# Weight-chunk split lookahead in the first layer's prologue

A Trainium2 kernel in Tile, reviewed for correctness before it was run.

## The reference

~~~python
import jax, jax.numpy as jnp
from jax import lax
import numpy as np
D_MODEL = 1024
BATCH = 1
SEQ = 256
DEPTH = 2
PLE_DIM = 256
N_BRANCHES = 3
POOL_WINDOWS = (2, 4, 8, 16)
POOL_GROUPS = 4
POOL_WIDTH = D_MODEL
POOL_GROUP_DIM = POOL_WIDTH // POOL_GROUPS
ATTN_GROUPS = ((128, 1), (512, 4), (2048, 16))
ATTN_HEADS_PER_GROUP = 4
ATTN_HEADS = ATTN_HEADS_PER_GROUP * len(ATTN_GROUPS)
ATTN_HEAD_DIM = 128
ATTN_WIDTH = ATTN_HEADS * ATTN_HEAD_DIM
ATTN_OUT_WIDTH = ATTN_HEADS_PER_GROUP * ATTN_HEAD_DIM
ALIBI_MAX_BIAS = 8.0
NEG_INF = -1e30
HGRN_HEADS = 8
HGRN_HEAD_DIM = 128
HGRN_WIDTH = HGRN_HEADS * HGRN_HEAD_DIM
HGRN_CHUNK = 32
FFN_HIDDEN = ((8 * D_MODEL + 3 * 256 - 1) // (3 * 256)) * 256
IN_SIZES = (POOL_WIDTH, ATTN_WIDTH, ATTN_WIDTH, ATTN_WIDTH,
            HGRN_WIDTH, HGRN_WIDTH, HGRN_WIDTH, HGRN_WIDTH, HGRN_WIDTH,
            N_BRANCHES * D_MODEL)
IN_WIDTH = sum(IN_SIZES)
DEEPNORM_ALPHA = (2 * DEPTH) ** 0.25
DEEPNORM_BETA = (8 * DEPTH) ** -0.25
LN_EPS = 1e-5
RMS_EPS = 1e-6
kernel_name = "hybrid_pool_dilattn_hgrn2_encoder"
def layer_norm(x, g, b):
    xf = x.astype(jnp.float32)
    mu = jnp.mean(xf, axis=-1, keepdims=True)
    var = jnp.mean(jnp.square(xf - mu), axis=-1, keepdims=True)
    y = (xf - mu) * lax.rsqrt(var + LN_EPS)
    return (y * g.astype(jnp.float32) + b.astype(jnp.float32)).astype(x.dtype)
def multiscale_pool(a, pool_w, pool_scale):
    B, S, _ = a.shape
    af = a.astype(jnp.float32).reshape(B, S, POOL_GROUPS, POOL_GROUP_DIM)
    csum = jnp.concatenate([jnp.zeros_like(af[:, :1]), jnp.cumsum(af, axis=1)], axis=1)
    pos = jnp.arange(S, dtype=jnp.int32)[:, None]
    half = jnp.asarray(POOL_WINDOWS, jnp.int32)[None, :] // 2
    lo = jnp.clip(pos - half, 0, S)
    hi = jnp.clip(pos + half, 0, S)
    grp = jnp.arange(POOL_GROUPS, dtype=jnp.int32)[None, :]
    wsum = csum[:, hi, grp] - csum[:, lo, grp]
    count = (hi - lo).astype(jnp.float32)[None, :, :, None]
    mixed = wsum / count - af
    y = jnp.einsum('bsgc,gcd->bsgd', mixed, pool_w.astype(jnp.float32))
    return (y.reshape(B, S, POOL_WIDTH) * pool_scale.astype(jnp.float32)).astype(a.dtype)
def dilated_band_attention(q, k, v, dilation, side, slopes):
    B, S, H, Dh = q.shape
    L = S // dilation
    nb = -(-L // side)
    Lp = nb * side
    def to_sub(t):
        return t.astype(jnp.float32).reshape(B, L, dilation, H, Dh).transpose(0, 2, 3, 1, 4)
    qs = jnp.pad(to_sub(q), ((0, 0), (0, 0), (0, 0), (0, Lp - L), (0, 0)))
    kv_pad = ((0, 0), (0, 0), (0, 0), (side, Lp - L + side), (0, 0))
    ks = jnp.pad(to_sub(k), kv_pad)
    vs = jnp.pad(to_sub(v), kv_pad)
    qb = qs.reshape(B, dilation, H, nb, side, Dh)
    def windows(t):
        tb = t.reshape(B, dilation, H, nb + 2, side, Dh)
        return jnp.concatenate([tb[:, :, :, :-2], tb[:, :, :, 1:-1], tb[:, :, :, 2:]], axis=4)
    kw, vw = windows(ks), windows(vs)
    scores = jnp.einsum('brhnqe,brhnke->brhnqk', qb, kw) * (Dh ** -0.5)
    r = jnp.arange(side, dtype=jnp.int32)[:, None]
    c = jnp.arange(3 * side, dtype=jnp.int32)[None, :]
    off = c - side - r
    kj = jnp.arange(nb, dtype=jnp.int32)[:, None, None] * side - side + c[None]
    valid = (jnp.abs(off)[None] <= side) & (kj >= 0) & (kj < L)
    dist = (jnp.abs(off) * dilation).astype(jnp.float32)
    bias = -slopes.astype(jnp.float32)[:, None, None, None] * dist[None, None]
    scores = jnp.where(valid, scores + bias, NEG_INF)
    lse = jax.nn.logsumexp(scores, axis=-1)
    probs = jnp.exp(scores - lse[..., None])
    o = jnp.einsum('brhnqk,brhnke->brhnqe', probs, vw)
    o = o.reshape(B, dilation, H, Lp, Dh)[:, :, :, :L].transpose(0, 3, 1, 2, 4).reshape(B, S, H, Dh)
    lse = lse.reshape(B, dilation, H, Lp)[..., :L].transpose(0, 3, 1, 2).reshape(B, S, H)
    return o, lse
def dilated_attention_mixer(q_raw, k_raw, v_raw):
    B, S, _ = q_raw.shape
    shp = (B, S, ATTN_HEADS, ATTN_HEAD_DIM)
    q, k, v = q_raw.reshape(shp), k_raw.reshape(shp), v_raw.reshape(shp)
    slopes = 2.0 ** (-ALIBI_MAX_BIAS * jnp.arange(1, ATTN_HEADS + 1, dtype=jnp.float32) / ATTN_HEADS)
    outs, lses = [], []
    for g, (window, dilation) in enumerate(ATTN_GROUPS):
        sl = slice(g * ATTN_HEADS_PER_GROUP, (g + 1) * ATTN_HEADS_PER_GROUP)
        o, l = dilated_band_attention(q[:, :, sl], k[:, :, sl], v[:, :, sl],
                                      dilation, window // (2 * dilation), slopes[sl])
        outs.append(o)
        lses.append(l)
    w = jax.nn.softmax(jnp.stack(lses, axis=0), axis=0)
    o = jnp.sum(w[..., None] * jnp.stack(outs, axis=0), axis=0)
    return o.reshape(B, S, ATTN_OUT_WIDTH).astype(q_raw.dtype)
def hgrn2_scan(q, k, v, log_f):
    B, S, H, Dk = q.shape
    Dv = v.shape[-1]
    C = HGRN_CHUNK
    N = S // C
    def chunks(t):
        return t.reshape(B, N, C, H, t.shape[-1]).transpose(1, 0, 3, 2, 4)
    qc, kc, vc, fc = chunks(q), chunks(k), chunks(v), chunks(log_f)
    b = jnp.cumsum(fc, axis=3)
    b_end = b[:, :, :, -1:]
    qe = qc * jnp.exp(b)
    kd = kc * jnp.exp(b_end - b)
    att = jnp.einsum('nbhte,nbhse->nbhts', qe, kc * jnp.exp(-b))
    lower = jnp.tril(jnp.ones((C, C), dtype=bool))
    o_intra = jnp.einsum('nbhts,nbhsv->nbhtv', jnp.where(lower, att, 0.0), vc)
    decay = jnp.exp(b_end[:, :, :, 0])
    def step(state, xs):
        qe_n, kd_n, v_n, decay_n = xs
        o_n = jnp.einsum('bhte,bhev->bhtv', qe_n, state)
        state = decay_n[..., None] * state + jnp.einsum('bhse,bhsv->bhev', kd_n, v_n)
        return state, o_n
    init = jnp.zeros((B, H, Dk, Dv), jnp.float32)
    _, o_inter = lax.scan(step, init, (qe, kd, vc, decay))
    o = o_intra + o_inter
    return o.transpose(1, 0, 3, 2, 4).reshape(B, S, H, Dv)
def hgrn2_bidirectional(q_raw, i_raw, f_fwd_raw, f_bwd_raw, g_raw, lb_fwd, lb_bwd, norm_w):
    B, S, _ = q_raw.shape
    def heads(t):
        return t.astype(jnp.float32).reshape(B, S, HGRN_HEADS, HGRN_HEAD_DIM)
    q = jax.nn.silu(heads(q_raw))
    v = heads(i_raw)
    def forget(raw, lb):
        lb = lb.reshape(HGRN_HEADS, HGRN_HEAD_DIM)
        z = heads(raw)
        f = lb + (1.0 - lb) * jax.nn.sigmoid(z)
        return (1.0 - lb) * jax.nn.sigmoid(-z), jnp.log(f)
    k_f, logf_f = forget(f_fwd_raw, lb_fwd)
    k_b, logf_b = forget(f_bwd_raw, lb_bwd)
    flip = lambda t: jnp.flip(t, axis=1)
    o = hgrn2_scan(q, k_f, v, logf_f) + flip(hgrn2_scan(flip(q), flip(k_b), flip(v), flip(logf_b)))
    o = o * lax.rsqrt(jnp.mean(jnp.square(o), axis=-1, keepdims=True) + RMS_EPS)
    o = o * norm_w.astype(jnp.float32).reshape(HGRN_HEADS, HGRN_HEAD_DIM) * jax.nn.silu(heads(g_raw))
    return o.reshape(B, S, HGRN_WIDTH).astype(q_raw.dtype)
def setup_inputs(seed: int = 0) -> dict:
    key = jax.random.key(seed)
    ks = jax.random.split(key, 20)
    f32 = jnp.float32
    def dense(k, shape, fan_in, scale=1.0):
        return jax.random.normal(k, shape, f32) * (scale * fan_in ** -0.5)
    def gain(k, shape):
        return 1.0 + 0.02 * jax.random.normal(k, shape, f32)
    def small(k, shape):
        return 0.02 * jax.random.normal(k, shape, f32)
    return {
        "x": jax.random.normal(ks[0], (BATCH, SEQ, D_MODEL), f32),
        "p": jax.random.normal(ks[1], (DEPTH, BATCH, SEQ, PLE_DIM), f32),
        "w_in": dense(ks[2], (DEPTH, D_MODEL, IN_WIDTH), D_MODEL),
        "pool_w": dense(ks[3], (DEPTH, POOL_GROUPS, POOL_GROUP_DIM, POOL_GROUP_DIM), POOL_GROUP_DIM),
        "pool_scale": gain(ks[4], (DEPTH, POOL_WIDTH)),
        "w_branch_a": dense(ks[5], (DEPTH, POOL_WIDTH, D_MODEL), POOL_WIDTH),
        "w_branch_b": dense(ks[6], (DEPTH, ATTN_OUT_WIDTH, D_MODEL), ATTN_OUT_WIDTH),
        "w_branch_c": dense(ks[7], (DEPTH, HGRN_WIDTH, D_MODEL), HGRN_WIDTH),
        "hgrn_lb_logits": 0.5 * jax.random.normal(ks[8], (DEPTH, 2 * HGRN_WIDTH), f32),
        "hgrn_norm_w": gain(ks[9], (DEPTH, HGRN_WIDTH)),
        "w_out": dense(ks[10], (DEPTH, D_MODEL, D_MODEL), D_MODEL, DEEPNORM_BETA),
        "ln1_g": gain(ks[11], (DEPTH, D_MODEL)),
        "ln1_b": small(ks[12], (DEPTH, D_MODEL)),
        "w_ffn_gate": dense(ks[13], (DEPTH, D_MODEL, FFN_HIDDEN), D_MODEL),
        "w_ffn_up": dense(ks[14], (DEPTH, D_MODEL, FFN_HIDDEN), D_MODEL),
        "w_ffn_down": dense(ks[15], (DEPTH, FFN_HIDDEN, D_MODEL), FFN_HIDDEN, DEEPNORM_BETA),
        "w_ple_proj": dense(ks[16], (DEPTH, PLE_DIM, D_MODEL), PLE_DIM, DEEPNORM_BETA),
        "w_ple_gate": dense(ks[17], (DEPTH, D_MODEL, D_MODEL), D_MODEL),
        "ln2_g": gain(ks[18], (DEPTH, D_MODEL)),
        "ln2_b": small(ks[19], (DEPTH, D_MODEL)),
    }
def reference(x, p, w_in, pool_w, pool_scale, w_branch_a, w_branch_b, w_branch_c,
              hgrn_lb_logits, hgrn_norm_w, w_out, ln1_g, ln1_b, w_ffn_gate, w_ffn_up,
              w_ffn_down, w_ple_proj, w_ple_gate, ln2_g, ln2_b):
    B, S, _ = x.shape
    lb = jnp.cumsum(jax.nn.softmax(hgrn_lb_logits.astype(jnp.float32), axis=0), axis=0)
    lb = lb - lb[:1]
    splits = np.cumsum(IN_SIZES)[:-1].tolist()
    for i in range(DEPTH):
        proj = jnp.einsum('bsd,de->bse', x, w_in[i])
        (a_in, q_att, k_att, v_att, q_h, i_h, ff_h, fb_h, g_h, gate_raw) = jnp.split(proj, splits, axis=-1)
        y_a = jnp.einsum('bsc,cd->bsd', multiscale_pool(a_in, pool_w[i], pool_scale[i]), w_branch_a[i])
        y_b = jnp.einsum('bsc,cd->bsd', dilated_attention_mixer(q_att, k_att, v_att), w_branch_b[i])
        y_c = jnp.einsum('bsc,cd->bsd',
                         hgrn2_bidirectional(q_h, i_h, ff_h, fb_h, g_h,
                                             lb[i, :HGRN_WIDTH], lb[i, HGRN_WIDTH:], hgrn_norm_w[i]),
                         w_branch_c[i])
        gates = jax.nn.sigmoid(gate_raw.astype(jnp.float32)).reshape(B, S, N_BRANCHES, D_MODEL)
        merged = (gates[:, :, 0] * y_a + gates[:, :, 1] * y_b + gates[:, :, 2] * y_c).astype(x.dtype)
        mix = jnp.einsum('bsd,de->bse', merged, w_out[i])
        x1 = layer_norm(DEEPNORM_ALPHA * x + mix, ln1_g[i], ln1_b[i])
        hidden = jax.nn.silu(jnp.einsum('bsd,df->bsf', x1, w_ffn_gate[i])) * jnp.einsum('bsd,df->bsf', x1, w_ffn_up[i])
        ffn = jnp.einsum('bsf,fd->bsd', hidden, w_ffn_down[i])
        ple = jnp.einsum('bsc,cd->bsd', p[i], w_ple_proj[i]) * jax.nn.sigmoid(jnp.einsum('bsd,de->bse', x1, w_ple_gate[i]))
        x = layer_norm(DEEPNORM_ALPHA * x1 + ffn + ple, ln2_g[i], ln2_b[i])
    return x
_drawn_inputs = setup_inputs
def setup_inputs(seed=0):
    import zlib
    import numpy as np
    out = dict(_drawn_inputs(seed))
    spreads = {}
    factors = {'pool_scale': 8.0, 'hgrn_lb_logits': 8.0, 'hgrn_norm_w': 8.0}
    for name, (base, spread) in spreads.items():
        noise = np.random.default_rng([zlib.crc32(name.encode()), seed]).standard_normal(out[name].shape)
        drawn = base * np.exp(spread * noise) if base else spread * noise
        out[name] = __import__('jax').numpy.asarray(drawn.astype(out[name].dtype))
    for name, factor in factors.items():
        out[name] = (out[name] * factor).astype(out[name].dtype)
    return out
~~~

## The kernel before

This version passed the check below.

Parts that the change does not touch are left out, as marked.

~~~python
from contextlib import ExitStack
import concourse.bass as bass
import concourse.tile as tile
from concourse import mybir
from concourse.masks import make_identity
from concourse._compat import with_exitstack
F32 = mybir.dt.float32
F32R = mybir.dt.float32r
I32 = mybir.dt.int32
AF = mybir.ActivationFunctionType
ALU = mybir.AluOpType
AX = mybir.AxisListType
P = 128
D = 1024
S = 256
KD = D // P
DEPTH = 2
ALPHA = (2 * DEPTH) ** 0.25
LN_EPS = 1e-5
RMS_EPS = 1e-6
FFN = 2816
NF = FFN // P
HEADS = 12
DH_SCALE = 128.0 ** -0.5
C_A, C_QA, C_KA, C_VA, C_QH, C_IH, C_FF, C_FB, C_GH, C_GATE = (
    0, 1024, 2560, 4096, 5632, 6656, 7680, 8704, 9728, 10752)
K_DIST = 0
K_MASK = K_DIST + 1024
K_TRIF = K_MASK + 544
K_TRIB = K_TRIF + 64
K_EDGE = K_TRIB + 64
K_END = K_EDGE + 4 * 16
# ... lines 33 to 66 left out
def trunk(ctx: ExitStack, tc: tile.TileContext, x, p, w_in, pool_w, pool_scale, w_branch_a,
# ... lines 68 to 70 left out
    V, A, PE, G = nc.vector, nc.scalar, nc.tensor, nc.gpsimd
    ctx.enter_context(tc.manual_schedule(engines={
        mybir.EngineType.Activation, mybir.EngineType.DVE, mybir.EngineType.PE}))
    cst = ctx.enter_context(tc.tile_pool(name="cst", bufs=1))
    sl = ctx.enter_context(tc.tile_pool(name="sl", bufs=1))
    wp = ctx.enter_context(tc.tile_pool(name="wp", bufs=3))
    tp = ctx.enter_context(tc.tile_pool(name="tp", bufs=1))
    sm = ctx.enter_context(tc.tile_pool(name="sm", bufs=4))
    psg = ctx.enter_context(tc.tile_pool(name="psg", bufs=4, space=bass.MemoryType.PSUM))
    pst = ctx.enter_context(tc.tile_pool(name="pst", bufs=4, space=bass.MemoryType.PSUM))
    def slot(tag, shape, dt=F32):
        return sl.tile(shape, dt, tag=tag, name=tag)
    def work(shape, dt=F32):
        return tp.tile(shape, dt, tag="w", bufs=7, name="w")
    ring = []
    def misc(shape, dt=F32, done=True):
        ring.append(done)
        return tp.tile(shape, dt, tag="m", bufs=4, name="m")
    def pair():
# ... lines 90 to 92 left out
        return len(ring) - 2, [tp.tile([P, 512], F32, tag="m", bufs=4, name="m") for _ in range(2)]
    def unpair(i):
        ring[i] = ring[i + 1] = True
    def half2k(shape, dt=F32):
        return tp.tile(shape, dt, tag="h", bufs=10, name="h")
    def small(shape, tag):
        return sm.tile(shape, F32, tag=tag, name=tag)
    def gbank():
        return psg.tile([P, 512], F32, tag="g", name="g")
    def tbank():
        return pst.tile([P, 512], F32, tag="t", name="t")
    def f(ap):
        return ap.bitcast(F32)
    ident = cst.tile([P, P], F32, name="ident")
# ... lines 107 to 160 left out
    NCH = len(chunks)
    raw, split = {}, {}
    pos = {"dma": 0, "split": 0, "use": 0}
    def dma_begin():
        i = pos["dma"]
        src, k = chunks[i]
        t = wp.tile([P, k, 2048 // k], F32, tag="raw", name="raw")
# ... lines 168 to 174 left out
    def split_begin():
# ... lines 176 to 178 left out
        hi = wp.tile([P, k, 2048 // k], F32R, tag="whi", name="whi")
        lo = wp.tile([P, k, 2048 // k], F32R, tag="wlo", name="wlo")
# ... lines 181 to 190 left out
    def flush():
        if late:
            late.pop()()
    def split_chunk():
        flush()
        if pos["split"] < NCH:
# ... lines 197 to 269 left out
    def step_end(then=None, budget=3000, banks=1, need=0, keep=2):
# ... lines 271 to 273 left out
        while pend:
# ... lines 275 to 280 left out
            fn()
        split_chunk()
    def mm3(ps, a, b, first, last):
        (ah, al), (bh, bl) = a, b
# ... lines 285 to 399 left out
    def hgrn_task(l, hp, q, ff, kf, fb, kb, vt, gt, oh, ol):
        F, B = attF, attB
# ... lines 402 to 411 left out
        for d in range(2):
# ... lines 413 to 429 left out
            QI, KI = work([P, 512]), work([P, 512])
# ... lines 431 to 444 left out
            QL = work([P, 2, 5, 64])
            KL = None
            qb = range(1, 4) if fwd else range(0, 3)
            kb_ = range(0, 3) if fwd else range(1, 4)
            for L, blks, src, intra, own, far, fac in (
                    (QL, qb, q, QI, e, la, Ct), (KL, kb_, kt, KI, la, e, Rt)):
                if L is None:
                    L = KL = work([P, 2, 5, 64])
# ... lines 453 to 551 left out
        free(1)
        yield None
        yield from banks_for(1)
        pt = tbank()
        for h in range(2):
            hs = slice((2 * hp + h) * P, (2 * hp + h + 1) * P)
            for t in range(2):
                PE.transpose(pt[:, h * S + t * P:h * S + (t + 1) * P], gt[:, t, hs], ident)
        for h in range(2):
            k = 2 * hp + h
            nw = vec[:, 16 + 8 * l + k:17 + 8 * l + k]
            split_to(oh[:, k, :], ol[:, k, :], pt[:, h * S:(h + 1) * S], nw)
            if h == 1:
                free(1)
            yield 400
    def attn_task(j, qs, ks, va, vb, ob):
        hh = j % 2
        sj = slope(j)
        js = slice(j * P, (j + 1) * P)
        yield None
        sc_ring, scs = yield from pair()
        yield from banks_for(2)
        pss = []
        for t in range(2):
            ts_ = slice(hh * S + t * P, hh * S + (t + 1) * P)
            ps = tbank()
            PE.matmul(ps[:, 0:256], lhsT=qs[0][:, ts_], rhs=ks[0][:, hh * S:(hh + 1) * S], start=True, stop=True)
            PE.matmul(ps[:, 256:384], lhsT=qs[1][:, ts_], rhs=ks[1][:, ts_], start=True, stop=True)
            PE.matmul(ps[:, 384:512], lhsT=qs[2][:, ts_], rhs=ks[2][:, ts_], start=True, stop=True)
            pss.append(ps)
        scored[0] += 1
        if scored[0] % 2 == 0:
            held[0] -= 6
        parts = []
        for t, ps in enumerate(pss):
            sc = scs[t]
            mx = small([P, 1], "mx")
            V.tensor_tensor_reduce(out=sc, in0=ps, in1=kc[:, K_DIST + 512 * t:K_DIST + 512 * t + 512],
                                   scale=sj, scalar=-3.0e38, op0=ALU.subtract, op1=ALU.max, accum_out=mx)
            nm = small([P, 1], "nm")
            V.tensor_scalar(out=nm, in0=mx, scalar1=-1.0, scalar2=None, op0=ALU.mult)
            den = small([P, 1], "den")
            A.activation(out=sc, in_=sc, func=AF.Exp, bias=nm, accum_out=den)
            free(1)
            parts.append((sc, den))
            yield 900
        for sc, den in parts:
            rd = small([P, 1], "rd")
            V.reciprocal(out=rd, in_=den)
            V.tensor_scalar(out=sc, in0=sc, scalar1=rd, scalar2=None, op0=ALU.mult)
            yield 500
        pts = []
        for sc, den in parts:
            yield None
            yield from banks_for(1)
            pp = tbank()
            for i in range(4):
                PE.transpose(pp[:, i * P:(i + 1) * P], sc[:, i * P:(i + 1) * P], ident)
            A.activation(out=sc, in_=pp, func=AF.Copy)
            free(1)
            pts.append(sc)
        yield None
        yield from banks_for(1)
        po = tbank()
        for t, pt in enumerate(pts):
            o = po[:, t * P:(t + 1) * P]
            PE.matmul(o, lhsT=va[:, 0, js], rhs=pt[:, 0:P], start=True, stop=False)
            PE.matmul(o, lhsT=va[:, 1, js], rhs=pt[:, P:2 * P], start=False, stop=False)
            PE.matmul(o, lhsT=va[:, t, 512 + j * P:512 + (j + 1) * P], rhs=pt[:, 2 * P:3 * P], start=False, stop=False)
            PE.matmul(o, lhsT=vb[:, t, js], rhs=pt[:, 3 * P:4 * P], start=False, stop=True)
        unpair(sc_ring)
        src = po[:, 0:S].rearrange("p (r i) -> p r i", r=2)
        def nat(a):
            return a.rearrange("p (i r) -> p r i", r=2)
        split_to(nat(ob[:, 0, j, :]), nat(ob[:, 1, j, :]), src)
        free(1)
        yield 400
    def pool_task(l, g, a, mix):
        while busy or scored[0] < 4 * l + 4:
            yield None
        busy.append(g)
        w = 2 << g
        h = w // 2
        cur = a
        lo = 0
        n = 272
        for s in range(g + 1):
            nxt = work([P, 2, 272])
            sh = 1 if s == 0 else 1 << (s - 1)
            l2 = lo + sh
            r2 = n if s == 0 else n - sh
            right = 0 if s == 0 else sh
            V.tensor_tensor(out=nxt[:, :, l2:r2], in0=cur[:, :, l2 - sh:r2 - sh],
                            in1=cur[:, :, l2 + right:r2 + right], op=ALU.add)
            cur, lo, n = nxt, l2, r2
            yield 620
        ed = kc[:, K_EDGE + 16 * g:K_EDGE + 16 * g + 16]
        V.tensor_tensor(out=cur[:, :, 8:8 + h], in0=cur[:, :, 8:8 + h],
                        in1=ed[:, None, 0:h].to_broadcast([P, 2, h]), op=ALU.mult)
        if h > 1:
            V.tensor_tensor(out=cur[:, :, 265 - h:264], in0=cur[:, :, 265 - h:264],
                            in1=ed[:, None, 8:7 + h].to_broadcast([P, 2, h - 1]), op=ALU.mult)
        V.scalar_tensor_tensor(out=a[:, :, 8:264], in0=cur[:, :, 8:264], scalar=1.0 / w, in1=a[:, :, 8:264],
                               op0=ALU.mult, op1=ALU.subtract)
        busy.clear()
        yield 850
        while held[0] + 2 > 10:
            yield None
        held[0] += 2
        mh, ml = half2k([P, 2, S], F32R), half2k([P, 2, S], F32R)
        split_to(mh, ml, a[:, :, 8:264])
        held[0] -= 1
        mix[g] = (mh, ml)
        yield 600
    xx = slot("xx", [P, KD, 2, S], F32R)
    xh, xl = xx[:, :, 0, :], xx[:, :, 1, :]
    load_x(0, 0)
    _, load0 = dma_begin()
    load0(slice(0, 1))
    load_x(1, 0)
    for k in range(1, 4):
        load0(slice(k, k + 1))
    load_x(0, 1)
    _, load1 = dma_begin()
    load1(slice(0, 1))
    load_x(1, 1)
    load1(slice(1, 2))
    load1(slice(2, 4))
    dma_chunk()
    kc = cst.tile([P, K_END], F32, name="kc")
    vec = cst.tile([P, 64], F32, name="vec")
    lb = cst.tile([P, 16], F32, name="lb")
    omlb = cst.tile([P, 16], F32, name="omlb")
    mhalf = cst.tile([P, 1], F32, name="mhalf")
    attF = cst.tile([P, 4, 64], F32, name="attF")
    attB = cst.tile([P, 4, 64], F32, name="attB")
    def load_constants():
        nc.sync.dma_start(out=kc, in_=consts)
        rows = tp.tile([64, P], F32, tag="h", bufs=10, name="rows")
        for i, src in enumerate((pool_scale, hgrn_norm_w)):
            nc.sync.dma_start(out=rows[16 * i:16 * i + 16, :], in_=src.rearrange("l (k p) -> (l k) p", p=P))
        nc.sync.dma_start(out=rows[32:64, :], in_=hgrn_lb_logits.rearrange("l (k p) -> (l k) p", p=P))
        psc = tbank()
        PE.transpose(psc[:, 0:64], rows, ident[0:64, 0:64])
        V.tensor_copy(out=vec, in_=psc[:, 0:64])
        lbm = cst.tile([P, 16], F32, name="lbm")
        lbe = cst.tile([P, 2, 16], F32, name="lbe")
        lbd = cst.tile([P, 16], F32, name="lbd")
        V.memset(mhalf, -0.5)
        V.tensor_tensor(out=lbm, in0=vec[:, 32:48], in1=vec[:, 48:64], op=ALU.max)
        for l in range(2):
            V.tensor_tensor(out=lbe[:, l, :], in0=vec[:, 32 + 16 * l:48 + 16 * l], in1=lbm, op=ALU.subtract)
        A.activation(out=lbe, in_=lbe, func=AF.Exp)
        V.tensor_tensor(out=lbd, in0=lbe[:, 0, :], in1=lbe[:, 1, :], op=ALU.add)
        V.reciprocal(out=lbd, in_=lbd)
        for l in range(2):
            V.tensor_tensor(out=lbe[:, l, :], in0=lbe[:, l, :], in1=lbd, op=ALU.mult)
        V.tensor_tensor(out=lb, in0=lbe[:, 0, :], in1=lbe[:, 1, :], op=ALU.add)
        V.tensor_tensor(out=lb, in0=lb, in1=lbe[:, 0, :], op=ALU.subtract)
        V.tensor_scalar(out=omlb, in0=lb, scalar1=-1.0, scalar2=1.0, op0=ALU.mult, op1=ALU.add)
        G.memset(attF, 0.0)
        G.memset(attB, 0.0)
    for l in range(DEPTH):
        vt = slot("s4", [P, 2, D])
        gt = slot("s5", [P, 2, D])
        def ev(hf, t, ps):
            A.activation(out=vt[:, t, 512 * hf:512 * hf + 512], in_=ps, func=AF.Copy)
        if l == 0:
            still = work([P, 512])
            V.memset(still, 0.0)
            def spin(n):
                for _ in range(n):
                    PE.matmul(idle[:, 0:S], lhsT=still[:, 0:P], rhs=still[:, 0:S], start=True, stop=True)
            idle = tbank()
            spin(2)
            ps = [gbank(), gbank()]
            split_x(0, 0, turn_x(0, 0))
            for i in range(2):
                _, hi_part, lo_part = split_begin()
                def piece(k):
                    hi_part(slice(k, k + 1))
                    lo_part(slice(k, k + 1))
                piece(0)
                w = use_chunk()
                tok_part(ps[0], w, i, 2, xtok, 0, ks=(0,))
                split_x(1, i, turn_x(1, i))
                piece(1)
                tok_part(ps[1], w, i, 2, xtok, 1, ks=(0,))
                for k in range(1, 4):
                    if k < 3:
                        piece(k + 1)
                    elif i == 0:
                        split_x(0, 1, turn_x(0, 1))
                    for t in range(2):
                        tok_part(ps[t], w, i, 2, xtok, t, ks=(k,))
            split_chunk()
            split_chunk()
            ev(0, 0, ps[0])
            ev(0, 1, ps[1])
            split_chunk()
            tok_block(xtok, lambda t, ps: ev(1, t, ps))
            load_constants()
        else:
            ws = [use_chunk() for _ in range(3)]
            ps = [[gbank(), gbank()] for _ in range(2)]
            def go(t, hf, i, passes=(0, 1, 2)):
                tok_part(ps[t][hf], ws[2 * hf + i], i, 2, xtok, t, passes)
            go(0, 0, 0, (0, 2))
            go(0, 0, 0, (1,))
            go(0, 0, 1, (0, 1))
            go(0, 1, 0, (0, 1))
            norm1.finish()
            norm1.lo[0]()
            norm1.finish_lo()
            norm1.lo[1]()
            go(1, 0, 0, (0, 2))
            go(0, 0, 1, (2,))
            ev(0, 0, ps[0][0])
            go(1, 0, 0, (1,))
            split_chunk()
            go(1, 0, 1, (0, 1))
            go(1, 0, 1, (2,))
            ev(0, 1, ps[1][0])
            split_chunk()
            go(0, 1, 0, (2,))
            go(1, 1, 0)
            split_chunk()
            ws.append(use_chunk())
            for t in range(2):
                go(t, 1, 1)
                ev(1, t, ps[t][1])
            split_chunk()
        oh, ol = slot("sa", [P, KD, S], F32R), slot("sb", [P, KD, S], F32R)
        va = slot("s6", [P, 2, D])
        vb = slot("s7", [P, 2, 512])
        for hp in range(4):
            five = []
            ps_q = gbank()
            gemm_cols(use_chunk(), xk, ps_q)
            def ev_q(ps=ps_q, five=five):
                q = half2k([P, 512])
                A.activation(out=q, in_=ps, func=AF.Sigmoid)
                V.tensor_tensor(out=q, in0=q, in1=ps, op=ALU.mult)
                five.append(q)
            step_end(ev_q, need=1)
            for d in range(2):
                ps = gbank()
                gemm_cols(use_chunk(), xk, ps)
                def ev_f(ps=ps, d=d, hp=hp, five=five):
                    ft, kt = half2k([P, 514]), half2k([P, 512])
                    A.activation(out=ft[:, 1:513], in_=ps, func=AF.Sigmoid)
                    V.tensor_scalar(out=ft[:, 0:514:513], in0=ft[:, 1:513:511], scalar1=1.0, scalar2=1.0,
                                    op0=ALU.max, op1=ALU.min)
                    A.activation(out=kt, in_=ps, func=AF.Sigmoid, scale=-1.0)
                    if l > 0:
                        for h in range(2):
                            i = 8 * d + 2 * hp + h
                            V.tensor_scalar(out=ft[:, 1 + h * S:1 + (h + 1) * S], in0=ft[:, 1 + h * S:1 + (h + 1) * S],
                                            scalar1=omlb[:, i:i + 1], scalar2=lb[:, i:i + 1], op0=ALU.mult, op1=ALU.add)
                            V.tensor_scalar(out=kt[:, h * S:(h + 1) * S], in0=kt[:, h * S:(h + 1) * S],
                                            scalar1=omlb[:, i:i + 1], scalar2=None, op0=ALU.mult)
                    five.extend((ft, kt))
                    if d == 1:
                        tasks.append(("hgrn", hgrn_task(l, hp, *five, vt, gt, oh, ol)))
                step_end(ev_f, need=2)
            if hp == 0:
                for hf in range(2):
                    def ev(t, ps, hf=hf):
                        s = misc([P, 512])
                        A.activation(out=s, in_=ps, func=AF.Sigmoid)
                        V.tensor_tensor(out=gt[:, t, 512 * hf:512 * hf + 512], in0=ps, in1=s, op=ALU.mult)
                        if hf == 1 and t == 1:
                            gated.add(l)
                    tok_block(xtok, ev)
            for g in {1: (0, 1), 3: (2,)}.get(hp, ()):
                def ev(t, ps, g=g):
                    dst = va[:, t, 512 * g:512 * g + 512] if g < 2 else vb[:, t, :]
                    A.activation(out=dst, in_=ps, func=AF.Copy)
                tok_block(xperm, ev)
        ob = slot("s8", [P, 2, 4, S], F32R)
        for jp in range(2):
            qk = []
            for i in range(6):
                ps = gbank()
                gemm_cols(use_chunk(), xk, ps)
                def ev_qk(ps=ps, jp=jp, i=i, qk=qk):
                    t = half2k([P, 512])
                    for h in range(2):
                        A.activation(out=t[:, h * S:(h + 1) * S].rearrange("p (r i) -> p r i", r=2),
                                     in_=ps[:, h * S:(h + 1) * S].rearrange("p (i r) -> p r i", r=2),
                                     func=AF.Copy, scale=DH_SCALE / slope(2 * jp + h) if i < 3 else 1.0)
                    qk.append(t)
                    if i == 5:
                        for h in range(2):
                            tasks.append((f"attn{jp}", attn_task(2 * jp + h, qk[0:3], qk[3:6], va, vb, ob)))
                step_end(ev_qk, 3300, need=1, keep=3)
        mix = {}
        for g in range(4):
            ps = gbank()
            gemm_cols(use_chunk(), xk, ps)
            def ev_a(ps=ps, g=g):
                a = half2k([P, 2, 272])
                A.activation(out=a[:, :, 8:264], in_=ps.rearrange("p (m t) -> p m t", t=S), func=AF.Copy)
                for c0 in (0, 264):
                    V.tensor_scalar(out=a[:, :, c0:c0 + 8], in0=a[:, :, 8:16], scalar1=0.0, scalar2=0.0,
                                    op0=ALU.max, op1=ALU.min)
                tasks.append(("pool", pool_task(l, g, a, mix)))
            step_end(ev_a, need=1)
        finish("hgrn")
        mg = slot("s4", [P, 2, D])
        def gate(ps, s):
            A.activation(out=s, in_=ps, func=AF.Tanh, scale=0.5)
            return s
        def branch(n, gates, act, first=False, pieces=2, then=None):
            def ev_gate(t, ps):
                gate(ps, gates[:, t, :])
            def ev(t, ps):
                s, dst = gates[:, t, :], mg[:, t, 512 * n:512 * n + 512]
                if first:
                    V.scalar_tensor_tensor(out=dst, in0=s, scalar=1.0, in1=ps, op0=ALU.add, op1=ALU.mult)
                else:
                    V.scalar_tensor_tensor(out=s, in0=s, scalar=1.0, in1=ps, op0=ALU.add, op1=ALU.mult)
                    V.tensor_tensor(out=dst, in0=dst, in1=s, op=ALU.add)
            tok_block(xtok, ev_gate)
            tok_block(act, ev, n=pieces)
        def tok_of(hi, lo):
            return lambda k, t: (hi(k)[:, t * P:(t + 1) * P], lo(k)[:, t * P:(t + 1) * P])
        for n in range(2):
            branch(n, slot("s5", [P, 2, 512]), tok_of(lambda k: oh[:, k, :], lambda k: ol[:, k, :]), first=True)
        finish("attn1")
        for n in range(2):
            branch(n, slot("s7", [P, 2, 512]), tok_of(lambda k: ob[:, 0, k, :], lambda k: ob[:, 1, k, :]), pieces=1)
        pT = slot("s7", [P, 2, S])
        nc.scalar.dma_start(out=pT, in_=p[l, 0].rearrange("(t p) c -> p t c", p=P))
        finish("pool")
        ph, pl_ = slot("s6", [P, KD, S], F32R), slot("s5", [P, KD, S], F32R)
        w = use_chunk()
        for g in range(4):
            ps = tbank()
            mh, ml = mix[g]
            for m in range(2):
                for k in range(2):
                    ms = slice(m * P, (m + 1) * P)
                    mm3(ps[:, m * S:(m + 1) * S], (w[0][:, 2 * g + k, ms], w[1][:, 2 * g + k, ms]),
                        (mh[:, k, :], ml[:, k, :]), k == 0, k == 1)
            for m in range(2):
                i = 2 * g + m
                if m == 1:
                    held[0] -= 2
                split_to(ph[:, i, :], pl_[:, i, :], ps[:, m * S:(m + 1) * S], vec[:, 8 * l + i:8 * l + i + 1])
        step_end()
        mh, ml = slot("sa", [P, KD, S], F32R), slot("sb", [P, KD, S], F32R)
        def turn(n):
            for j in (2 * n, 2 * n + 1):
                ps = tbank()
                for k in range(2):
                    for t in range(2):
                        c0 = (2 * j + k) * P
                        PE.transpose(ps[:, k * S + t * P:k * S + (t + 1) * P], mg[:, t, c0:c0 + P], ident)
                ks = slice(2 * j, 2 * j + 2)
                v = ps.rearrange("p (k t) -> p k t", t=S)
                A.activation(out=mh[:, ks, :], in_=v, func=AF.Copy, scale=0.5)
                V.scalar_tensor_tensor(out=ml[:, ks, :], in0=v, scalar=0.5, in1=f(mh[:, ks, :]),
                                       op0=ALU.mult, op1=ALU.subtract)
        def turn_later(n):
            yield None
            turn(n)
            yield 1300
        for n in range(2):
            branch(n, slot("s8", [P, 2, 512]), tok_of(lambda k: ph[:, k, :], lambda k: pl_[:, k, :]))
            if n == 0:
                tasks.append(("turn", turn_later(0)))
        tpp = slot("s8", [P, 2, 2, S], F32R)
        tph, tpl = tpp[:, 0], tpp[:, 1]
        ps = tbank()
        for k in range(2):
            for t in range(2):
                PE.transpose(ps[:, k * S + t * P:k * S + (t + 1) * P], pT[:, t, k * P:(k + 1) * P], ident)
        split_to(tph.rearrange("p k t -> p (k t)"), tpl.rearrange("p k t -> p (k t)"), ps)
        gb = load_gb("s5", ln1_g[l], ln1_b[l])
        def rows_gemm(n, act, norms, between=None):
            banks = [[gbank(), gbank()], [gbank(), gbank()]]
            def part(i, w, t, hf, ks=(0, 1)):
                cs = slice(512 * hf, 512 * hf + 512)
                for k in ks:
                    mm3(banks[t][hf], act(2 * i + k, t), (w[0][:, k, cs], w[1][:, k, cs]),
                        i == 0 and k == 0, i == n - 1 and k == 1)
            for i in range(n - 2):
                w = use_chunk()
                for t in range(2):
                    for hf in range(2):
                        part(i, w, t, hf)
                if i == 0 and between is not None:
                    between()
                step_end()
            flush()
            a, b = (n - 2, use_chunk()), (n - 1, use_chunk())
            for hf in range(2):
                part(*a, 0, hf)
                part(*b, 0, hf)
                norms[0].add(hf, banks[0][hf])
# ... lines 953 to 1008 left out
        go(1, 0, (2,))
        split_chunk()
        go(0, 1, (2,))
        ev(0, 0, ps[0])
        split_chunk()
        go(1, 1)
        ev(0, 1, ps[1])
        split_chunk()
        tok_block(xtok, lambda t, ps: ev(1, t, ps))
        hs = [slot(tag, [P, 2, 4, S], F32R) for tag in ("sa", "sb", "s4", "s5", "s8")]
# ... lines 1019 to 1056 left out
_INS = ['x', 'p', 'w_in', 'pool_w', 'pool_scale', 'w_branch_a', 'w_branch_b', 'w_branch_c',
        'hgrn_lb_logits', 'hgrn_norm_w', 'w_out', 'ln1_g', 'ln1_b', 'w_ffn_gate', 'w_ffn_up',
        'w_ffn_down', 'w_ple_proj', 'w_ple_gate', 'ln2_g', 'ln2_b']
_OUTS = [((1, S, D), 'float32')]
def kernel(**inputs):
# ... lines 1062 to 1070 left out
    for name, a in given.items():
        a = _np.ascontiguousarray(a)
        arrays[f"in_{name}_dram"] = a
        args.append(nc.dram_tensor(f"in_{name}_dram", a.shape, _mybir.dt.from_np(a.dtype), kind="ExternalInput").ap())
    for i, (shape, dtype) in enumerate(_OUTS):
        dt = _mybir.dt.from_np(_np.dtype(dtype))
        args.append(nc.dram_tensor(f"out_{i}_dram", shape, dt, kind="ExternalOutput").ap())
# ... lines 1078 to 1083 left out
~~~

## The change

The kernel streams weights as chunks: each is loaded by DMA into `raw`, split by the elementwise engines into float32r high and low parts, and consumed by three-pass matmuls. The change has the first layer's opening prepare one more chunk before the second half of the HGRN value projection. With one more split in hand, the tensor engine should find its weights ready when it reaches the following blocks. Later steps keep their pattern of one split per chunk used.

~~~diff
--- before.py
+++ after.py
@@ -748,8 +748,9 @@
             split_chunk()
             ev(0, 0, ps[0])
             ev(0, 1, ps[1])
             split_chunk()
+            split_chunk()
             tok_block(xtok, lambda t, ps: ev(1, t, ps))
             load_constants()
         else:
             ws = [use_chunk() for _ in range(3)]
~~~

## The check

The check is the build for the chip, then a run in the instruction-level simulator with its race detector on. The run must end, and the outputs must be finite and agree with the reference within bounds. The ways it can end:

A. it passes
B. a data race: two accesses to the same memory (SBUF, PSUM or DRAM) that nothing orders, a PSUM bank conflict among them
C. a semaphore race: a wait that different increments can meet, or an increment or clear that is not ordered with a wait and can change what the wait sees
D. deadlock or hang: instructions wait on each other for ever, whether the build finds the cycle, the simulator stops, or the run times out
E. NaN or inf turns up in an output or on the way
F. wrong values: finite, but they differ from the reference by more than the check allows
G. a read of memory that was never written or still holds another tile's data, or an access out of bounds
H. the build refuses the kernel: no space, an operand or instruction that the hardware rules do not allow, or a check of the builder such as low-precision accumulation
I. the chip stops the program with an error

## The review, before the run

**Lookahead count.** `whi` and `wlo` come from `wp`, which has `bufs=3`, so three split chunks can be live at once.

- The prologue loop splits and uses chunks 0 and 1, giving split=2, use=2.
- The two `split_chunk()` calls after it split chunks 2 and 3. Chunks 0 and 1 have had all their matmuls issued, so slots are available.
- The `split_chunk()` after the `ev` calls splits chunk 4. Chunks 2, 3 and 4 now fill all three slots, with use=2.
- The added call splits chunk 5, giving split=6, use=2. Chunk 5 needs the slot of chunk 2, whose readers are in the `tok_block` that follows.

This point alone does not block. PE can run chunk 2 without chunk 5, because `xtok` is already written and two of the four `gbank` slots are free.

**The surplus persists.** The visible steps pair one use with one `split_chunk`: `step_end` ends in `split_chunk()`, and layer 1's opening has four uses and four splits. The only visible limit is `pos["split"] < NCH`. From here, the split of chunk n+3 is emitted before the matmuls of chunk n instead of after them. ACT, DVE and PE are under `tc.manual_schedule`, so a split waiting for a slot also holds every later instruction on its engine.

In an ordinary `gemm_cols` / `step_end` step this is tolerable. The PE work ahead of chunk n's first matmul needs only ACT/DVE results emitted before the split. It fails wherever PE needs ACT/DVE work emitted after the split, before chunk n's last matmul.

**Layer 1 opening, least trusted.** `ws = [use_chunk() for _ in range(3)]` takes chunks U, U+1 and U+2. In the old version exactly these three were split, and U+3 was split only after `go(1, 0, 0, (1,))`, the last use of U. Now U+3 has already been emitted. Its wait runs in a circle:

- The split of U+3 on ACT/DVE waits for one of U, U+1, U+2 to be released.
- U's readers include `go(1, 0, 0, (0, 2))`, U+1's include `go(1, 0, 1, (0, 1))`, and U+2's include `go(1, 1, 0)`. All of them read token half 1.
- Token half 1 comes from `norm1.finish()` and `norm1.finish_lo()`, whose elementwise work is emitted after the split of U+3.
- That work sits behind the blocked split in engine order.

No slot can come free, so this is a cycle.

**Earlier places with the same shape.** `finish("hgrn")`, `finish("attn1")` and `finish("pool")` drain tasks after the preceding split. A pending `hgrn_task` or `attn_task` can have PE transposes fed by new ACT/DVE work, and those precede the next chunk's matmuls in PE order. The opening of the `w_ple_gate` product also places its `split_chunk()` after `go(1, 0, (2,))`, like layer 1. The cycle may therefore close already in layer 0. Tile allocates the slot at the first write of `hi`/`lo`, so the scheduler should run out of ready work during the build.

**Checked and found safe.**

- `raw`: each split should still be paired with a DMA, though that code is hidden. DMA is not the blocking resource.
- PSUM: the four `g` banks and four `t` banks are unchanged, and the change adds no bank use.
- Races: Tile derives the semaphores from tile accesses, and the change adds no manual wait or increment.
- Values and uninitialised reads: chunk order is unchanged, so each `use_chunk` gets the same data. Arithmetic is untouched.
- SBUF space: pool sizes are unchanged.
- End of stream: the guard on `NCH` makes the surplus call harmless there.

The remaining doubt is a hidden line in `split_begin` or `step_end` that absorbs the surplus. The fixed `split_chunk()` positions argue against it.

Chances: A 6%, B 1%, C 1%, D 87%, E 0.5%, F 1%, G 1.5%, H 2%, I 0%.

Forecast: D.

## The result

The version deadlocked.

~~~text
DeadlockException: Deadlock detected!
Tile whi_2410 (needed by I-2412, InstActivation from kernel.py::184) is waiting for a slot of tag 'whi' (without tag= or offset=, a tile's tag is its name) of pool 'wp' (bufs=3); all of that tag's slots are held by whi_2161, whi_2238, whi_2321.
Tile t_2478 (needed by I-2479, InstMatmult from kernel.py::578) is waiting for a slot of tag 't' (without tag= or offset=, a tile's tag is its name) of pool 'pst' (bufs=4); all of that tag's slots are held by t_2438, t_2458, t_2462, t_2474.
Tile raw_2538 (needed by I-2539, InstDMACopy from kernel.py::170) is waiting for a slot of tag 'raw' (without tag= or offset=, a tile's tag is its name) of pool 'wp' (bufs=3); all of that tag's slots are held by raw_2236, raw_2319, raw_2408.
If the tiles on a line above must be live at the same time, raise bufs= for their tag or give some of them another tag.
  line 1079, in kernel: with _tile.TileContext(nc) as tc:
~~~

## The repair

A later version passed the same check. Against the failing version:

~~~diff
--- before.py
+++ after.py
@@ -290,18 +290,20 @@
             if m == 1:
                 amid()
             for k in range(nk):
                 ms = slice((m0 + m) * P, (m0 + m + 1) * P)
                 mm3(ps[:, m * S:(m + 1) * S], (w[0][:, k, ms], w[1][:, k, ms]),
                     act(k), k == 0, k == nk - 1)
     def gemm_wide(w, ps):
         for m in range(2):
             ms = slice(m * P, (m + 1) * P)
+            if m == 1:
+                amid()
             for k in range(KD):
                 wide = (ps[m], w[0][:, k, ms], xx[:, k].rearrange("p a t -> p (a t)"))
                 narrow = (ps[m][:, 0:S], w[1][:, k, ms], xx[:, k, 0, :])
                 for i, (o, a, b) in enumerate((wide, narrow) if k == 0 else (narrow, wide)):
                     PE.matmul(o, lhsT=a, rhs=b, start=k == 0 and i == 0, stop=k == KD - 1 and i == 1,
                               skip_group_check=True)
     def joined(ps, dst):
         for m in range(2):
             A.activation(out=dst[:, m, :], in_=ps[m][:, 0:S], func=AF.Copy)
@@ -662,26 +664,27 @@
         split_to(mh, ml, a[:, :, 8:264])
         held[0] -= 1
         mix[g] = (mh, ml)
         yield 600
     xx = slot("xx", [P, KD, 2, S], F32R)
     xh, xl = xx[:, :, 0, :], xx[:, :, 1, :]
     load_x(0, 0)
     _, load0 = dma_begin()
     load0(slice(0, 1))
+    load0(slice(1, 2))
     load_x(1, 0)
-    for k in range(1, 4):
-        load0(slice(k, k + 1))
+    load0(slice(2, 3))
+    load0(slice(3, 4))
     load_x(0, 1)
     _, load1 = dma_begin()
     load1(slice(0, 1))
+    load1(slice(1, 2))
     load_x(1, 1)
-    load1(slice(1, 2))
     load1(slice(2, 4))
     dma_chunk()
     kc = cst.tile([P, K_END], F32, name="kc")
     vec = cst.tile([P, 64], F32, name="vec")
     lb = cst.tile([P, 16], F32, name="lb")
     omlb = cst.tile([P, 16], F32, name="omlb")
     mhalf = cst.tile([P, 1], F32, name="mhalf")
     attF = cst.tile([P, 4, 64], F32, name="attF")
     attB = cst.tile([P, 4, 64], F32, name="attB")
@@ -719,42 +722,51 @@
         if l == 0:
             still = work([P, 512])
             V.memset(still, 0.0)
             def spin(n):
                 for _ in range(n):
                     PE.matmul(idle[:, 0:S], lhsT=still[:, 0:P], rhs=still[:, 0:S], start=True, stop=True)
             idle = tbank()
             spin(2)
             ps = [gbank(), gbank()]
-            split_x(0, 0, turn_x(0, 0))
-            for i in range(2):
-                _, hi_part, lo_part = split_begin()
-                def piece(k):
-                    hi_part(slice(k, k + 1))
-                    lo_part(slice(k, k + 1))
-                piece(0)
-                w = use_chunk()
-                tok_part(ps[0], w, i, 2, xtok, 0, ks=(0,))
-                split_x(1, i, turn_x(1, i))
-                piece(1)
-                tok_part(ps[1], w, i, 2, xtok, 1, ks=(0,))
-                for k in range(1, 4):
-                    if k < 3:
-                        piece(k + 1)
-                    elif i == 0:
-                        split_x(0, 1, turn_x(0, 1))
-                    for t in range(2):
-                        tok_part(ps[t], w, i, 2, xtok, t, ks=(k,))
+            first = turn_x(0, 0)
+            spin(1)
+            split_x(0, 0, first)
+            _, hi_part, lo_part = split_begin()
+            def piece(k):
+                hi_part(slice(k, k + 1))
+                lo_part(slice(k, k + 1))
+            piece(0)
+            piece(1)
+            w = use_chunk()
+            tok_part(ps[0], w, 0, 2, xtok, 0, ks=range(2))
+            turned = turn_x(1, 0)
+            piece(2)
+            piece(3)
+            split_x(1, 0, turned)
+            tok_part(ps[0], w, 0, 2, xtok, 0, ks=range(2, 4))
+            tok_part(ps[1], w, 0, 2, xtok, 1, ks=range(2))
+            split_x(0, 1, turn_x(0, 1))
+            tok_part(ps[1], w, 0, 2, xtok, 1, ks=range(2, 4))
+            _, hi_part, lo_part = split_begin()
+            piece(0)
+            piece(1)
+            turned = turn_x(1, 1)
+            split_x(1, 1, turned)
+            piece(2)
+            piece(3)
+            w = use_chunk()
             split_chunk()
+            tok_part(ps[0], w, 1, 2, xtok, 0)
+            ev(0, 0, ps[0])
             split_chunk()
-            ev(0, 0, ps[0])
+            tok_part(ps[1], w, 1, 2, xtok, 1)
             ev(0, 1, ps[1])
-            split_chunk()
             split_chunk()
             tok_block(xtok, lambda t, ps: ev(1, t, ps))
             load_constants()
         else:
             ws = [use_chunk() for _ in range(3)]
             ps = [[gbank(), gbank()] for _ in range(2)]
             def go(t, hf, i, passes=(0, 1, 2)):
                 tok_part(ps[t][hf], ws[2 * hf + i], i, 2, xtok, t, passes)
             go(0, 0, 0, (0, 2))
@@ -827,43 +839,45 @@
             for g in {1: (0, 1), 3: (2,)}.get(hp, ()):
                 def ev(t, ps, g=g):
                     dst = va[:, t, 512 * g:512 * g + 512] if g < 2 else vb[:, t, :]
                     A.activation(out=dst, in_=ps, func=AF.Copy)
                 tok_block(xperm, ev)
         ob = slot("s8", [P, 2, 4, S], F32R)
         for jp in range(2):
             qk = []
             for i in range(6):
-                ps = gbank()
-                gemm_cols(use_chunk(), xk, ps)
+                ps = [gbank(), gbank()]
+                gemm_wide(use_chunk(), ps)
                 def ev_qk(ps=ps, jp=jp, i=i, qk=qk):
                     t = half2k([P, 512])
                     for h in range(2):
-                        A.activation(out=t[:, h * S:(h + 1) * S].rearrange("p (r i) -> p r i", r=2),
-                                     in_=ps[:, h * S:(h + 1) * S].rearrange("p (i r) -> p r i", r=2),
-                                     func=AF.Copy, scale=DH_SCALE / slope(2 * jp + h) if i < 3 else 1.0)
+                        dst = t[:, h * S:(h + 1) * S].rearrange("p (r i) -> p r i", r=2)
+                        a, b = (ps[h][:, c:c + S].rearrange("p (i r) -> p r i", r=2) for c in (0, S))
+                        scale = DH_SCALE / slope(2 * jp + h) if i < 3 else 1.0
+                        A.activation(out=dst, in_=a, func=AF.Copy, scale=scale)
+                        V.scalar_tensor_tensor(out=dst, in0=b, scalar=scale, in1=dst, op0=ALU.mult, op1=ALU.add)
                     qk.append(t)
                     if i == 5:
                         for h in range(2):
                             tasks.append((f"attn{jp}", attn_task(2 * jp + h, qk[0:3], qk[3:6], va, vb, ob)))
-                step_end(ev_qk, 3300, need=1, keep=3)
+                step_end(ev_qk, 2800, banks=2, need=1)
         mix = {}
         for g in range(4):
-            ps = gbank()
-            gemm_cols(use_chunk(), xk, ps)
+            ps = [gbank(), gbank()]
+            gemm_wide(use_chunk(), ps)
             def ev_a(ps=ps, g=g):
                 a = half2k([P, 2, 272])
-                A.activation(out=a[:, :, 8:264], in_=ps.rearrange("p (m t) -> p m t", t=S), func=AF.Copy)
+                joined(ps, a[:, :, 8:264])
                 for c0 in (0, 264):
                     V.tensor_scalar(out=a[:, :, c0:c0 + 8], in0=a[:, :, 8:16], scalar1=0.0, scalar2=0.0,
                                     op0=ALU.max, op1=ALU.min)
                 tasks.append(("pool", pool_task(l, g, a, mix)))
-            step_end(ev_a, need=1)
+            step_end(ev_a, 2600, banks=2, need=1)
         finish("hgrn")
         mg = slot("s4", [P, 2, D])
         def gate(ps, s):
             A.activation(out=s, in_=ps, func=AF.Tanh, scale=0.5)
             return s
         def branch(n, gates, act, first=False, pieces=2, then=None):
             def ev_gate(t, ps):
                 gate(ps, gates[:, t, :])
             def ev(t, ps):
~~~

## Which parts matter

Each of these was run through the same check:

- only the part of the repair at lines 299 to 299 (from `for k in range(KD):`) of the failing version: deadlocked, as before
- only the part of the repair at lines 671 to 673 (from `load_x(1, 0)`) of the failing version: deadlocked, as before
- only the part of the repair at lines 677 to 751 (from `load_x(1, 1)`) of the failing version: passed the check
- only the part of the repair at lines 841 to 843 (from `A.activation(out=t[:, h * S:(h + 1) * S].rearrange("p (r i) -> p r i",`) of the failing version: was refused by the build ("IndexError: too many indices for AP: access pattern is 1-dimensional, but 2 were indexed /   line 850, in trunk: step_end(ev_qk, 3300, need=1, keep=3) /   line 281, in step_end: fn()")
- only the part of the repair at lines 848 to 860 (from `step_end(ev_qk, 3300, need=1, keep=3)`) of the failing version: deadlocked, as before

## Why

**Fault.** The added `split_chunk()` takes one weight chunk too many before `tok_block(xtok, lambda t, ps: ev(1, t, ps))`. Pool `wp` has `bufs=3`. The old prologue enters that block with five chunks split and two used, so chunks 2, 3 and 4 already fill every `whi` slot. The new line makes it six. The visible steps keep one split per use, so from then on the split of chunk n+3 stands in code before the matmuls of chunk n, whose slot it needs.

**Order of events.** The suffixes come from one running count: whi_2410, then its `lo` tile, then I-2412. In code order:

1. whi_2161, whi_2238 and whi_2321 are taken.
2. I-2412, the activation at kernel.py::184 in `split_begin`, needs a fourth `whi` slot.
3. t_2438, t_2458, t_2462 and t_2474 take the four `t` banks.
4. I-2479 needs a fifth. Line 578 is the first score matmul of `attn_task`.

The spacing matches `attn_task`. One `tbank()` and three `PE.matmul` make four numbers, as from t_2458 to t_2462 and from t_2474 to t_2478. The six numbers from 2466 match the first bank's steps up to its `free(1)` (`mx`, reduce, `nm`, scale, `den`, Exp); of these only the reduce reads the bank. Two tiles of the next `pair()` follow.

So the code that empties t_2458 had been emitted, and `free(1)` had counted it free. The scheduler had not run it. The reduce is on DVE, so DVE must be held as well; the engines are under `tc.manual_schedule` and ACT stands at I-2412, so DVE most likely waits for ACT work behind it.

**The cycle.** ACT waits for a `whi` slot. The oldest is held by a chunk with matmuls still to come after I-2479 on PE. PE waits at I-2479 for a bank. The bank is emptied by work behind I-2412, on ACT or on DVE work that depends on ACT. The `raw` line closes no loop of its own; it looks like loading backed up behind the stopped splits.

**Repair.** The part at lines 677 to 751 alone passed, so it decides. It has two `split_begin()` and three `split_chunk()`, five splits before the `tok_block` instead of six. Its chunk 3 takes the slot of chunk 0 and its chunk 4 the slot of chunk 1, each after that chunk's matmuls are emitted. This removes the cause. The smallest repair is to delete the added line, which gives back the earlier version, and that one passed. The new order of loads, `turn_x` and pieces in the same part was not run apart from the count, but the old order passed with five.

**No part in the cure.** `amid()` in `gemm_wide` (line 299), the load order at 671 to 673 and lines 848 to 860 each left the deadlock in place. Lines 841 to 843 alone were refused, since they index `ps[h]` while `ps` is still a single bank. They belong with the wide matmul.

**Not settled.** Which layer or step this was. Whether the task ran inside a `gemm_cols` or under `finish`: the 25 numbers between I-2412 and t_2438 would fit one `g` bank and a half of 8 × 3 matmuls, but `gemm_cols`, `amid` and `mm3` are mostly not shown. How DVE is blocked is not shown either.

## On a chip

No program comes out, because the build stops at the deadlock. Were the same order emitted with semaphores, it should hang: the Trainium skill, "PSUM — Partial Sum Buffer", states that the ScalarE and VectorE queues are strict FIFO and that matmuls start in program order, so neither side could step past its wait. Not run.

## The review in hindsight

The forecast was right. The deciding step was the count: split=6 and use=2 against `bufs=3`, with the surplus carried forward by one split per use and with engines under `tc.manual_schedule`.

Its place of least trust, the layer 1 opening, is not where the tool stopped. The stuck matmul is in `attn_task`, closer to the review's paragraph on earlier places with the same shape, which names pending tasks. Whether the layer 1 cycle would also close was not run.

One flaw is real. The review closed PSUM with "the four `g` banks and four `t` banks are unchanged, and the change adds no bank use." That looks only at how many banks are taken, not at when they are given back. The `t` banks are emptied by ACT/DVE work placed behind the blocked split, and `attn_task` calls `free(1)` as soon as that work is emitted. That ACT and DVE empty these banks, and the early `free(1)`, are visible in the printed code; where the tasks are emitted is only partly shown. The bank shortage is what stopped PE. The direct transpose dependency that the review named was not the reported wait.

The remark that an ordinary `gemm_cols` / `step_end` step "is tolerable" is not confirmed. A call to `amid()` between the two halves of what looks like `gemm_cols` shows only in the repair's context, so no blame falls there.

## What to carry to other kernels

When a change adds one more prefetch or lookahead step, count the tiles live at that point against `bufs=` and see whether later steps ever give the surplus back. When engine order is fixed by hand, a write that waits for a slot also holds everything behind it on that engine, including the work that empties PSUM banks. Ask whether the reader that will free the slot comes, in its own engine's order, after anything that needs that held work. A counter that marks a bank free when its copy is emitted does not say that the copy can run.
